# A change to a kernel

A Trainium2 kernel in raw Bass. Each change is traced through the code before it is run; then its result is given, and at the end why.

## The inputs

From the reference program:

~~~python
D_MODEL = 1024
BATCH = 1
SEQ = 256
DEPTH = 2
EPS = 1e-6
HEAD_DIM = 64
ATT_HEADS = 4
ATT_WIDTH = ATT_HEADS * HEAD_DIM
DILATED_PATTERNS = ((128, 1), (512, 4), (2048, 16))
ATT_BLOCK = 128
REL_BUCKETS = 32
REL_MAX_DISTANCE = 2048
GLA_HEADS = 4
GLA_DK = 64
GLA_DV = 128
GLA_RANK = 16
GLA_TAU = 16.0
GLA_CHUNK = 64
CONV_CH = 256
CONV_WIDTH = 3
MIX_WIDTH = ATT_WIDTH + GLA_HEADS * GLA_DV + CONV_CH
SPLIT_SIZES = (ATT_WIDTH, ATT_WIDTH, ATT_WIDTH,
               GLA_HEADS * GLA_DK, GLA_HEADS * GLA_DK,
               GLA_HEADS * GLA_DV, GLA_HEADS * GLA_DV,
               GLA_RANK,
               CONV_CH, CONV_CH, CONV_CH)
IN_COLS = 3 * ATT_WIDTH + 2 * GLA_HEADS * GLA_DK + 2 * GLA_HEADS * GLA_DV + GLA_RANK + 3 * CONV_CH
FFN_DENSE = 2816
N_EXPERTS = 8
TOP_K = 2
FFN_EXPERT = 3584
N_DENSE = (DEPTH + 1) // 2
N_MOE = DEPTH // 2
kernel_name = "hybrid_dilated_gla_shortconv_moe"
_drawn_inputs = setup_inputs
def setup_inputs(seed: int = 0) -> dict:
    key = jax.random.key(seed)
    ks = jax.random.split(key, 20)
    f32 = jnp.float32
    def nrm(k, shape, fan_in):
        return jax.random.normal(k, shape, f32) * fan_in ** -0.5
    def gain(k, shape):
        return 1.0 + 0.02 * jax.random.normal(k, shape, f32)
    return {
        "x": jax.random.normal(ks[0], (BATCH, SEQ, D_MODEL), f32),
        "w_mix_in": nrm(ks[1], (DEPTH, D_MODEL, IN_COLS), D_MODEL),
        "w_mix_out": nrm(ks[2], (DEPTH, MIX_WIDTH, D_MODEL), MIX_WIDTH),
        "g_mix": gain(ks[3], (DEPTH, D_MODEL)),
        "rel_bias": 0.2 * jax.random.normal(ks[4], (REL_BUCKETS, ATT_HEADS), f32),
        "gla_w_gate": nrm(ks[5], (DEPTH, GLA_RANK, GLA_HEADS * GLA_DK), GLA_RANK),
        "gla_b_gate": 0.1 * jax.random.normal(ks[6], (DEPTH, GLA_HEADS * GLA_DK), f32),
        "gla_g_norm": gain(ks[7], (DEPTH, GLA_DV)),
        "conv_w": nrm(ks[8], (DEPTH, CONV_WIDTH, CONV_CH), CONV_WIDTH),
        "g_ffn": gain(ks[9], (DEPTH, D_MODEL)),
        "ffn_w1": nrm(ks[10], (N_DENSE, D_MODEL, FFN_DENSE), D_MODEL),
        "ffn_w3": nrm(ks[11], (N_DENSE, D_MODEL, FFN_DENSE), D_MODEL),
        "ffn_w2": nrm(ks[12], (N_DENSE, FFN_DENSE, D_MODEL), FFN_DENSE),
        "moe_router": nrm(ks[13], (N_MOE, D_MODEL, N_EXPERTS), D_MODEL),
        "moe_w1": nrm(ks[14], (N_MOE, N_EXPERTS, D_MODEL, FFN_EXPERT), D_MODEL),
        "moe_w3": nrm(ks[15], (N_MOE, N_EXPERTS, D_MODEL, FFN_EXPERT), D_MODEL),
        "moe_w2": nrm(ks[16], (N_MOE, N_EXPERTS, FFN_EXPERT, D_MODEL), FFN_EXPERT),
        "g_final": gain(ks[17], (D_MODEL,)),
    }
def setup_inputs(seed=0):
    import zlib
    import numpy as np
    out = dict(_drawn_inputs(seed))
    spreads = {}
    factors = {}
    for name, (base, spread) in spreads.items():
        noise = np.random.default_rng([zlib.crc32(name.encode()), seed]).standard_normal(out[name].shape)
        drawn = base * np.exp(spread * noise) if base else spread * noise
        out[name] = __import__('jax').numpy.asarray(drawn.astype(out[name].dtype))
    for name, factor in factors.items():
        out[name] = (out[name] * factor).astype(out[name].dtype)
    return out
~~~

## The kernel

This version passes the check below. Parts that the changes do not touch are left out, as marked.

~~~python
from contextlib import ExitStack
import numpy as np
import concourse.bass as bass
from concourse import mybir
F32 = mybir.dt.float32
F32R = mybir.dt.float32r
I32 = mybir.dt.int32
U8 = mybir.dt.uint8
ALU = mybir.AluOpType
ACT = mybir.ActivationFunctionType
AX = mybir.AxisListType.X
ds = bass.ds
P = 128
D = 1024
SEQ = 256
NT = SEQ // P
KD = D // P
# ... lines 18 to 24 left out
EXPERTS = 8
F_DENSE = 2816
F_EXPERT = 3584
FC = 512
BLOCK = 2048
LEVELS = 7
GROUPS = 3
CAP = 32 * GROUPS
# ... lines 33 to 37 left out
RING = 18
RING_MORE = 14
PER_EXPERT = 42
PER_SWEEP = PER_EXPERT * EXPERTS
# ... lines 42 to 66 left out
K_ID, K_IOTA, K_DOWN = 0, P, 2 * P
K_SLOT = K_DOWN + 16
K_LEV = K_SLOT + GROUPS + 1
K_COLS = K_LEV + 9 * P
# ... lines 71 to 76 left out
    slot, use, before, count, last = {}, {}, {}, [0] * SLOTS, [None] * SLOTS
# ... lines 78 to 82 left out
        use[n], last[s] = count[s], n
    return slot, use, before
def shape_constants():
# ... lines 86 to 98 left out
    c[:, K_DOWN:K_DOWN + 16] = np.tile(np.arange(EXPERTS, 0, -1), 2)
# ... lines 100 to 111 left out
def trunk(nc, x_in, w_mix_in, w_mix_out, g_mix, rel_bias, gla_w_gate, gla_b_gate, gla_g_norm, conv_w,
# ... lines 113 to 116 left out
    with ctx:
        at = [(nc.sbuf_base + 31) // 32 * 32]
        def place(name, cols, dt=F32, offset=None):
            size = 1 if dt == U8 else 4
            where = at[0] if offset is None else offset
            t = nc.alloc_sbuf_tensor_at(name, [P, cols], dt, offset=where)
            if offset is None:
                at[0] += (cols * size + 31) // 32 * 32
            return t
# ... lines 126 to 130 left out
        x = place("x", NT * D)
        h_at = at[0]
        h = place("h", NT * D)
        f_at = at[0]
        f_hi = place("f_hi", KD * SEQ, F32R)
        f_lo = place("f_lo", KD * SEQ, F32R)
        consts = place("consts", K_COLS - 9 * P)
        sums_at = at[0]
        sums = place("sums", 9 * P, F32R)
# ... lines 140 to 147 stand in the diff
        g_row = place("g_row", D)
        ffn_arena = at[0]
        qT = place("qT", 512)
        kT = place("kT", 512)
# ... lines 152 to 171 left out
        pT = place("pT", 1536, offset=base["qT"])
        mixed = [place(f"mixed{i}", 512, offset=base["bias0"] + 2048 * i) for i in range(3)]
        decays = [decay, place("decay_b", 512, offset=base["bias0"] + 2048 * 3)]
        log_hi = place("log_hi", 512, F32R, offset=cross_at)
        setup_sums = place("setup_sums", 9 * P, offset=base["qT"])
        go = place("go", 1024, offset=base["bias0"] + 4 * 2048)
        z_a = place("z_a", 512, offset=base["bias0"] + 4 * 2048 + 3 * 2048 + 4 * 2048)
        z_b = place("z_b", 512, offset=base["bias0"] + 4 * 2048 + 3 * 2048 + 5 * 2048)
# ... lines 180 to 185 left out
        setup_router = place("setup_router", 64, offset=base["bias0"] + 5 * 2048 + 256)
# ... lines 187 to 195 left out
        xe = place("xe", KD * CAP)
        gate = [place(f"gate{i}", GROUPS * 256) for i in range(2)]
        gT = [place(f"gT{i}", GROUPS * 256, offset=o) for i, o in enumerate((at[0], h_at))]
        at[0] += 4 * GROUPS * 256
        y_hi = place("y_hi", GROUPS * 256, F32R)
        y_lo = place("y_lo", GROUPS * 256, F32R, offset=h_at + 4 * D)
        pickT = place("pickT", GROUPS * SEQ, F32R)
        diag = place("diag", SEQ, F32R)
        pick = place("pick", NT * CAP, F32R, offset=sums_at)
        ones_r = place("ones_r", P, F32R, offset=sums_at + 4 * NT * CAP)
# ... lines 206 to 209 left out
        ring = [place(f"ring{i}", BLOCK, offset=ring_at[i]) for i in range(RING)]
        assert max(mix_end, dense_end, moe_end) <= nc.sbuf_usable_end, (mix_end, dense_end, moe_end)
        xn_hi = place("xn_hi", NT * D, F32R, offset=f_at)
        xn_lo = place("xn_lo", NT * D, F32R, offset=f_at + 4 * NT * D)
        sq, ms, rs = small[:, 0:2], small[:, 2:4], small[:, 4:6]
        sq8, ms8, rs8 = small[:, 8:16], small[:, 16:24], small[:, 24:32]
        top, neg, rsum, rinv = small[:, 32:40], small[:, 40:48], small[:, 48:56], small[:, 56:64]
        power = small[:, 64:72]
        conv_k = small[:, 72:84]
        gnorm = small[:, 84:86]
        logit = small[:, 88:104]
# ... lines 221 to 227 stand in the diff
        most_int = nc.alloc_sbuf_tensor_at("most_int", [P, 8], I32, offset=max(mix_end, dense_end, moe_end) + 256)
        order = nc.alloc_sbuf_tensor_at("order", [P, 8], I32, offset=max(mix_end, dense_end, moe_end) + 256 + 32)
        versus = nc.alloc_sbuf_tensor_at("versus", [P, 64], F32, offset=router_at)[:, 0:49]
        counts, load, rank = small[:, 8:16], small[:, 16:24], small[:, 24:32]
        limit = small[:, 32:40]
        ones = nc.alloc_sbuf_tensor_at("ones", [P, P], F32, offset=max(mix_end, dense_end, moe_end) + 320)
        psum = ctx.enter_context(nc.psum_tensor("psum", [P, 8 * 512], F32))
        bank = [psum[:, 512 * i:512 * (i + 1)] for i in range(8)]
        bias_dram = nc.dram_tensor("bias_by_distance", [P, NH * 512], F32).ap()
        bias_once = nc.dram_tensor("bias_once", [NH, 512], F32).ap()
        def sem(name):
            return ctx.enter_context(nc.semaphore(name))
        raw_full = [sem(f"raw_full{i}") for i in range(SLOTS)]
        hi_ready, lo_ready, block_used = sem("hi_ready"), sem("lo_ready"), sem("block_used")
        raw_first, hi_first, lo_first = sem("raw_first"), sem("hi_first"), sem("lo_first")
        bias_spread, out_half = sem("bias_spread"), sem("out_half")
        warm_set, g_ps = sem("warm_set"), sem("g_ps")
        x_loaded = [sem(f"x_loaded{t}") for t in range(NT)]
        consts_loaded, tables_loaded, params_loaded = sem("consts_loaded"), sem("tables_loaded"), sem("params_loaded")
        hot_loaded, first_gains, gains_loaded = sem("hot_loaded"), sem("first_gains"), sem("gains_loaded")
        gate_loaded = sem("gate_loaded")
        bias_ps, bias_sb, bias_stored, bias_loaded = (sem(n) for n in ("bias_ps", "bias_sb", "bias_stored", "bias_loaded"))
        ones_set, power_set, router_split = sem("ones_set"), sem("power_set"), sem("router_split")
        masks_set, c_ps, c_sb, sums_set = sem("masks_set"), sem("c_ps"), sem("c_sb"), sem("sums_set")
        x_ready, squares, means, roots, h_ready = (sem(n) for n in ("x_ready", "squares", "means", "roots", "h_ready"))
        hT_ps, hT_hi, hT_ready = sem("hT_ps"), sem("hT_hi"), sem("hT_ready")
        q_ps, glr_ps, gq_ps, z_ps = (sem(n) for n in ("q_ps", "glr_ps", "gq_ps", "z_ps"))
        qk_sb, glr_sb, cin_sb, gqk_sb, av_sb, ln_sb = (sem(n) for n in ("qk_sb", "glr_sb", "cin_sb", "gqk_sb", "av_sb", "ln_sb"))
        log_ready, log_cast, log_split = sem("log_ready"), sem("log_cast"), sem("log_split")
        e_ps, decay_sb, level_sb, s_ps, s_sb = (sem(n) for n in ("e_ps", "decay_sb", "level_sb", "s_ps", "s_sb"))
        att_ps, logits_sb, top_sb, exp_sb, prob_ready = (sem(n) for n in ("att_ps", "logits_sb", "top_sb", "exp_sb", "prob_ready"))
        pT_ps, pT_sb, atto_ps = sem("pT_ps"), sem("pT_sb"), sem("atto_ps")
        gv_ps, gv_sb, gr_ps, gr_sb, gr_silu = (sem(n) for n in ("gv_ps", "gv_sb", "gr_ps", "gr_sb", "gr_silu"))
        conv_sb, o_ps, sq8_sb, ms8_sb, rs8_sb, go_sb, go_ps, out_ps = (
            sem(n) for n in ("conv_sb", "o_ps", "sq8_sb", "ms8_sb", "rs8_sb", "go_sb", "go_ps", "out_ps"))
        mix_hi, mix_ready = sem("mix_hi"), sem("mix_ready")
        h1_ps, h3_ps, silu_sb, g_ready, gT_ps, gT_h, gT_ready, y_ps = (
            sem(n) for n in ("h1_ps", "h3_ps", "silu_sb", "g_ready", "gT_ps", "gT_h", "gT_ready", "y_ps"))
        logit_ps, gdiff_sb, gexp_sb, chosen_sb, place_ps, place_sb, count_sb, xn_h, xn_ready = (
            sem(n) for n in ("logit_ps", "gdiff_sb", "gexp_sb", "chosen_sb", "place_ps", "place_sb", "count_sb", "xn_h", "xn_ready"))
        moe_full = [sem(f"moe_full{i}") for i in range(RING)]
        moe_used, e_silu, e_g, e_gT = (sem(n) for n in ("moe_used", "e_silu", "e_g", "e_gT"))
# ... lines 270 to 276 stand in the diff
        act_step, dve_step = sem("act_step"), sem("dve_step")
# ... lines 278 to 285 stand in the diff
            o = 512 * (4, 2)[n % 2]
            return psum[:, o:o + 1024]
        def quarter(f, j, t):
            return f[:, 4 * j * SEQ:4 * (j + 1) * SEQ].rearrange("p (k s) -> p k s", k=4)[:, :, t * P:(t + 1) * P]
# ... lines 290 to 292 left out
        def blocks_done(sweep, p, turn=0):
            return PER_EXPERT * turn + (RING + PER_SWEEP * sweep + 2 * 4 + p + 1)
        def y_count(sweep, e, turn=0):
# ... lines 296 to 312 left out
        def fills(f):
            if f < PER_SWEEP:
                return f // RING + 1
            first = -(-(PER_SWEEP - ring_slot(f)) // RING)
            return first + (f - PER_SWEEP) // RING_MORE + 1
# ... lines 318 to 324 left out
        def _(sp):
            def fill(n, src, rows, cols, turn=0, per=0, uses=0):
# ... lines 327 to 329 left out
                until = None if before is None else sp.lower_val(per * turn + before + 1)
                load = sp.dma_start(dst, src)
                if until is not None:
                    load.wait_op(lo_ready, until, "sem-ge")
# ... lines 334 to 336 left out
            def mixer(l):
                b = BASE[l]
                w = ktiles(w_mix_in[l])
                for i, (c, nc_, k, nk) in enumerate(MIX_IN):
# ... lines 341 to 346 left out
                    if l == 0 and i == 3:
                        sp.dma_start(setup_sums[:], consts_in[:, K_LEV:]).then_inc(tables_loaded, 16)
                        sp.dma_start(consts[:, P:], consts_in[:, P:K_LEV]).then_inc(tables_loaded, 16)
# ... lines 350 to 353 left out
            def dense_chunk(c, turn):
# ... lines 355 to 361 left out
                for k in range(2):
                    rows = ffn_w2[0][ds(turn * FC + (c * FC + 2 * P * k), 2 * P), :]
# ... lines 364 to 374 left out
            def load_up(f, who, turn, j, some=None):
                nk = 1 if j < STEPS - 1 else 2
                cols = 4 * QUARTER[j]
                for b in some or range(KD // nk):
                    to, until = free_slot(f + b, turn)
                    to = to[:].rearrange("p (k i c) -> p k i c", k=nk, i=2)
                    for i, w in enumerate((moe_w1, moe_w3)):
                        src = w[0].rearrange("e (k p) c -> p e k c", p=P)
                        src = src[:, ds(who, 1), nk * b:nk * (b + 1), 1024 * j:1024 * j + cols]
                        sp.dma_start(to[:, :, i, :], src.rearrange("p e k c -> p (e k) c")
                                     ).wait_op(moe_used, until, "sem-ge").then_inc(moe_full[ring_slot(f + b)], 16)
            def load_down(f, who, turn, j):
                w = moe_w2[0].rearrange("e (n p k) d -> n p e k d", p=P, k=2)
                for b in range(QUARTER[j] // 64):
                    to, until = free_slot(f + b, turn)
                    for k in range(2):
                        src = w[4 * j + b, :, ds(who, 1), k, :].rearrange("p e d -> p (e d)")
                        sp.dma_start(to[:, D * k:D * (k + 1)], src
                                     ).wait_op(moe_used, until, "sem-ge").then_inc(moe_full[ring_slot(f + b)], 16)
# ... lines 394 to 423 left out
            for t in range(NT):
                sp.dma_start(x[:, t * D:(t + 1) * D], x_in[0, t * P:(t + 1) * P, :]).then_inc(x_loaded[t], 16)
            sp.dma_start(consts[:, 0:P], consts_in[:, 0:P]).then_inc(consts_loaded, 16)
# ... lines 427 to 444 left out
            for t in range(NT):
                sp.wait_ge(h_ready, 8 + t + 1)
                sp.dma_start(out[0, t * P:(t + 1) * P, :], h[:, t * D:(t + 1) * D]).then_inc(stored, 16)
# ... lines 448 to 511 left out
        def _(act):
            def split(n, turn=0, per=0):
# ... lines 514 to 519 left out
                nc.scalar.copy(whi[w][:, 0:size], raw[s][:, 0:size]).then_inc(hi_ready, 1)
# ... lines 521 to 524 left out
            def turn_hi(i, t):
                for j in range(2):
                    act.wait_ge(hT_ps, 4 * i + 2 * t + j + 1)
                    nc.scalar.copy(quarter(f_hi, j, t), four(bank[2 * t + j])).then_inc(hT_hi, 1)
            step = [0]
            def link(ins):
                step[0] += 1
                ins.then_inc(act_step, 1)
                act.wait_ge(act_step, step[0])
            def mixer(l):
                b = BASE[l]
                act.wait_ge(gr_ps, l + 1)
                nc.scalar.copy(gr[:, 0:512], bank[4][:]).then_inc(gr_sb, 1)
                act.wait_ge(block_used, b + 1)
                nc.scalar.copy(av[:], bank[5][:]).then_inc(av_sb, 1)
                split(b + 6)
                act.wait_ge(block_used, b + 3)
                nc.scalar.copy(gr[:, 512:1024], bank[6][:]).then_inc(gr_sb, 1)
# ... lines 543 to 546 left out
                nc.scalar.copy(glr[0:RANK, :], bank[2][0:RANK, 0:256]).then_inc(glr_sb, 1)
                act.wait_ge(block_used, b + 5)
                nc.scalar.copy(cin[:], bank[3][:]).then_inc(cin_sb, 1)
# ... lines 550 to 553 left out
                nc.scalar.copy(qT[:], bank[0][:]).then_inc(qk_sb, 1)
                act.wait_ge(block_used, b + 7)
                nc.scalar.copy(kT[:], bank[1][:]).then_inc(qk_sb, 1)
# ... lines 557 to 563 left out
                nc.scalar.copy(log_hi[:], log_a[:]).then_inc(log_cast, 1)
                act.wait_ge(gv_ps, l + 1)
                nc.scalar.copy(gv[:, 0:512], bank[5][:]).then_inc(gv_sb, 1)
# ... lines 567 to 575 left out
                nc.scalar.copy(gv[:, 512:1024], bank[6][:]).then_inc(gv_sb, 1)
# ... lines 577 to 590 left out
                nc.scalar.copy(gkT[:], bank[5][:]).then_inc(gqk_sb, 1)
                for j in range(3):
                    act.wait_ge(pT_ps, 3 * l + j + 1)
                    nc.scalar.copy(pT[:, 512 * j:512 * (j + 1)], bank[j][:]).then_inc(pT_sb, 1)
# ... lines 595 to 604 left out
                nc.scalar.copy(f_hi[:, 0:512], bank[0][:]).then_inc(mix_hi, 1)
                act.wait_ge(conv_sb, l + 1)
                nc.scalar.copy(f_hi[:, 512:1024], cy[:]).then_inc(mix_hi, 1)
# ... lines 608 to 635 left out
            def d_gT(c, t, turn=0, width=FC):
                act.wait_ge(gT_ps, 2 * turn + 2 * c + t + 1)
                nc.scalar.copy(gT_hi[t][:, 0:width], bank[2 * t][:, 0:width]).then_inc(gT_h, 1)
# ... lines 639 to 664 left out
                    split(BASE[1] + 4)
                    split(BASE[1] + 5)
            def silu(sweep, j, p, e, turn, n):
                act.wait_ge(moe_used, blocks_done(sweep, p + PER_EXPERT * e, turn))
# ... lines 669 to 677 stand in the diff
                if last:
                    n = groups(sweep, e) - 1
                    act.wait_ge(down_end, sweep + 1)
                    nc.scalar.copy(y_hi[:, 0:256 * n], bank[6][:, 0:256 * n]).then_inc(y_sb, 1)
                    act.wait_ge(moe_used, blocks_done(sweep, PER_EXPERT * e + 33))
                    nc.scalar.copy(y_hi[:, 256 * n:256 * (n + 1)], bank[7][:, 0:256]).then_inc(y_sb, 1)
                    return
                gathered(turn + (EXPERTS * sweep + e + 1))
                act.wait_ge(moe_used, blocks_done(sweep, PER_EXPERT * e + 37, turn))
# ... lines 687 to 693 stand in the diff
                    expert(sweep, 2, turn=e)
                expert(sweep, EXPERTS - 1, last=True)
            for t in range(NT):
                norm_squares(0, t)
            act.wait_ge(raw_first, 16)
            nc.scalar.copy(whi[0][:, 0:1024], raw[raw_slot[0]][:, 0:1024]).then_inc(hi_first, 1)
            turn_hi(0, 0)
            act.wait_ge(raw_full[raw_slot[0]], 16)
            nc.scalar.copy(whi[0][:, 1024:2048], raw[raw_slot[0]][:, 1024:2048]).then_inc(hi_ready, 1)
            turn_hi(0, 1)
            act.wait_ge(bias_ps, 1)
            nc.scalar.copy(setup_bias[0:NH, :], bank[4][0:NH, :]).then_inc(bias_sb, 1)
# ... lines 706 to 712 stand in the diff
            dense_chunk(0)
            dense_chunk(1)
            with act.Fori(0, DENSE_FULL - 3) as c:
                dense_chunk(2, c)
# ... lines 717 to 720 left out
            for t in range(NT):
                nc.scalar.copy(xn_hi[:, t * D:(t + 1) * D], h[:, t * D:(t + 1) * D]).then_inc(xn_h, 1)
# ... lines 723 to 729 left out
            with act.If(count > CAP):
# ... lines 731 to 735 left out
        def _(dve):
            step = [0]
            def link(ins):
                step[0] += 1
                ins.then_inc(dve_step, 1)
                dve.wait_ge(dve_step, step[0])
# ... lines 742 to 747 left out
            def rest(dst, src, hi, sem_in, value, sem_out):
                dve.wait_ge(sem_in, value)
                nc.vector.tensor_tensor(dst, src, hi.bitcast(F32), ALU.subtract).then_inc(sem_out, 1)
            def norm_row(i, t):
                dve.wait_ge(squares, 2 * i + t + 1)
                nc.vector.tensor_scalar(ms[:, t:t + 1], sq[:, t:t + 1], 1.0 / D, EPS, ALU.mult, ALU.add).then_inc(means, 1)
                dve.wait_ge(roots, 2 * i + t + 1)
                if i == 0:
                    dve.wait_ge(g_ps, 1)
                    nc.vector.scalar_tensor_tensor(h[:, t * D:(t + 1) * D], psum[:, 6 * 512:8 * 512], rs[:, t:t + 1],
                                                   x[:, t * D:(t + 1) * D], ALU.mult, ALU.mult).then_inc(h_ready, 1)
                    return
                dve.wait_ge(gains_loaded, 16 * min(i, 4))
                nc.vector.scalar_tensor_tensor(h[:, t * D:(t + 1) * D], x[:, t * D:(t + 1) * D], rs[:, t:t + 1],
                                               g_row[:], ALU.mult, ALU.mult).then_inc(h_ready, 1)
# ... lines 763 to 771 left out
            def mixer(l):
# ... lines 773 to 778 left out
                nc.vector.tensor_scalar(log_a[:], log_a[:], 1.0 / 16.0, None, ALU.mult).then_inc(log_ready, 1)
# ... lines 780 to 783 left out
                for t in range(NT):
# ... lines 785 to 796 left out
                    nc.vector.tensor_scalar(neg[:, NH * t:NH * (t + 1)], top[:, NH * t:NH * (t + 1)], -1.0, None,
                                            ALU.mult).then_inc(top_sb, 1)
# ... lines 799 to 810 left out
                def level_operands(i):
# ... lines 812 to 816 left out
                    nc.vector.tensor_tensor(to[:, :, 0, :], halves(gkT[:], i)[:, :, 0, :], e[:, :, 0, :],
                                            ALU.mult).then_inc(level_sb, 1)
                def level_scores(n):
# ... lines 820 to 827 left out
                    if n == 0:
                        one = ident().rearrange("p (g t) -> p g t", g=1).broadcast_to([P, 8, P])
                        nc.vector.tensor_tensor(dst, src, one, ALU.mult).then_inc(s_sb, 1)
# ... lines 831 to 847 left out
                nc.vector.tensor_tensor(cin[:], cin[:], bank[1][:], ALU.mult).then_inc(c_sb, 1)
# ... lines 849 to 873 left out
                nc.vector.tensor_tensor(cy[:], cy[:], bank[1][:], ALU.mult).then_inc(conv_sb, 1)
# ... lines 875 to 882 left out
                nc.vector.tensor_scalar(ms8, sq8, 1.0 / DV, EPS, ALU.mult, ALU.add).then_inc(ms8_sb, 1)
# ... lines 884 to 914 left out
            def d_mult(c, t, turn=0, width=FC):
# ... lines 916 to 918 left out
                nc.vector.tensor_tensor(gate_out[t][:, 0:width], gate_out[t][:, 0:width], bank[2 * t + 1][:, 0:width],
                                        ALU.mult).then_inc(g_ready, 1)
# ... lines 921 to 924 left out
            def dense_chunk(c, turn=0):
# ... lines 926 to 937 left out
                else:
# ... lines 939 to 942 left out
                    for t in range(NT):
                        dve.wait_ge(y_ps, c + 1) if t == 0 else dve.wait_ge(block_used, BASE[1])
                        for j in range(2):
                            o = D * t + 512 * j
                            ins = nc.vector.tensor_tensor(x[:, o:o + 512], x[:, o:o + 512], bank[4 + 2 * t + j][:],
                                                          ALU.add)
# ... lines 949 to 958 left out
                    split(BASE[1] + 5)
            def pick_rows(who):
                for t in range(NT):
# ... lines 962 to 973 stand in the diff
                        link(nc.vector.scalar_tensor_tensor(second, hot1, -3.0e38, logit, ALU.mult, ALU.add))
                    link(nc.vector.tensor_reduce(m, src.rearrange("p (t e) -> p t e", t=NT), AX, ALU.max))
                    for t in range(NT):
                        o = EXPERTS * t
                        ins = nc.vector.scalar_tensor_tensor(key[:, o:o + EXPERTS], src[:, o:o + EXPERTS], m[:, t:t + 1],
                                                             down, ALU.is_equal, ALU.mult)
                        if t == 0:
                            ins.then_inc(dve_step, 1)
# ... lines 982 to 1002 stand in the diff
                link(nc.vector.tensor_tensor(g2, gexp, g1, ALU.mult))
                for t in range(NT):
                    o = EXPERTS * t
                    link(nc.vector.tensor_scalar(hot2[:, o:o + EXPERTS], hot2[:, o:o + EXPERTS], g2[:, t:t + 1], None,
                                                 ALU.mult))
                for t in range(NT):
                    o = EXPERTS * t
                    link(nc.vector.scalar_tensor_tensor(gates[:, o:o + EXPERTS], hot1[:, o:o + EXPERTS], g1[:, t:t + 1],
                                                        hot2[:, o:o + EXPERTS], ALU.mult, ALU.add))
                order_experts()
                nc.vector.memset(small2[:, 54:55], 0.0).then_inc(added, 1)
            def order_experts():
                n = EXPERTS - 1
                dve.wait_ge(counts_sb, 1)
                link(nc.vector.scalar_tensor_tensor(load, counts, float(EXPERTS), consts[:, K_DOWN:K_DOWN + EXPERTS],
                                                    ALU.mult, ALU.add))
                other = load[:, 1:EXPERTS].rearrange("p (a b) -> p a b", a=1).broadcast_to([P, n, n])
                own = load[:, 1:EXPERTS].rearrange("p (a b) -> p a b", b=1).broadcast_to([P, n, n])
                pairs = versus.rearrange("p (a b) -> p a b", a=n)
                link(nc.vector.tensor_tensor(pairs, other, own, ALU.is_gt))
                link(nc.vector.tensor_reduce(rank[:, 1:EXPERTS], pairs, AX, ALU.add))
                place_ = consts[:, K_IOTA:K_IOTA + n].rearrange("p (a b) -> p a b", b=1).broadcast_to([P, n, n])
                ranks = rank[:, 1:EXPERTS].rearrange("p (a b) -> p a b", a=1).broadcast_to([P, n, n])
                number = consts[:, K_IOTA + 1:K_IOTA + EXPERTS].rearrange("p (a b) -> p a b", a=1)
                link(nc.vector.tensor_tensor(pairs, ranks, place_, ALU.is_equal))
                link(nc.vector.tensor_tensor(pairs, pairs, number.broadcast_to([P, n, n]), ALU.mult))
                link(nc.vector.memset(load, 0.0))
                link(nc.vector.tensor_reduce(load[:, 1:EXPERTS], pairs, AX, ALU.add))
# ... lines 1031 to 1039 left out
                nc.vector.tensor_scalar(most_int[:, 0:1], most, float(CAP), None, ALU.add).then_inc(count_sb, 1)
            def mult(sweep, j, e, turn):
# ... lines 1042 to 1044 left out
                nc.vector.tensor_tensor(hidden_, hidden_, banks(j, rows_)[:, :, q:2 * q], ALU.mult).then_inc(e_g, 1)
# ... lines 1046 to 1064 left out
            def expert(sweep, e, turn=0, last=False):
# ... lines 1066 to 1073 left out
                for j in range(1, STEPS):
                    mult(sweep, j, e, turn)
                if not last:
                    gathered(v + 1)
                picks_turned(sweep, e, v)
                if last:
                    n = 256 * (groups(sweep, e) - 1)
                    rest(y_lo[:, 0:n], bank[6][:, 0:n], y_hi[:, 0:n], y_sb, y_count(sweep, e) + 1, y_split)
                    rest(y_lo[:, n:n + 256], bank[7][:, 0:256], y_hi[:, n:n + 256], y_sb, y_count(sweep, e) + 2, y_split)
                else:
                    n = groups(sweep, e)
                    rest(rows_of(y_lo, n), down_rows(n), rows_of(y_hi, n), y_sb, y_count(sweep, e, turn) + 1, y_split)
                if not last:
                    dve.wait_ge(back_ps, turn + ((EXPERTS - 1) * sweep + e + 1))
                for t in range(NT):
# ... lines 1089 to 1093 left out
                    old = x[:, t * D:(t + 1) * D].rearrange("p (q c) -> p q c", q=4)
                    ins = nc.vector.scalar_tensor_tensor(old, back, gates[:, ds(who + EXPERTS * t, 1)], old,
                                                         ALU.mult, ALU.add)
# ... lines 1097 to 1102 left out
            def sweep_experts(sweep):
                if sweep:
                    for t in range(NT):
                        to = place1[:, EXPERTS * t:EXPERTS * (t + 1)]
# ... lines 1107 to 1113 stand in the diff
                    expert(sweep, 2, turn=e)
                expert(sweep, EXPERTS - 1, last=True)
            nc.vector.memset(ones[:], 1.0).then_inc(ones_set, 1)
            dve.wait_ge(ones_set, 1)
            nc.vector.tensor_copy(warm[:].rearrange("p (n c) -> p n c", n=4),
                                  ones[:].rearrange("p (n c) -> p n c", n=1).broadcast_to([P, 4, P])).then_inc(warm_set, 1)
# ... lines 1120 to 1125 left out
            first = raw[raw_slot[0]]
            dve.wait_ge(hi_first, 1)
            nc.vector.tensor_tensor(wlo[0][:, 0:1024], first[:, 0:1024], whi[0][:, 0:1024].bitcast(F32),
                                    ALU.subtract).then_inc(lo_first, 1)
            dve.wait_ge(hi_ready, 1)
            nc.vector.tensor_tensor(wlo[0][:, 1024:2048], first[:, 1024:2048], whi[0][:, 1024:2048].bitcast(F32),
                                    ALU.subtract).then_inc(lo_ready, 1)
            turn_lo(0, 0)
            turn_lo(0, 1)
# ... lines 1135 to 1141 stand in the diff
            dve.wait_ge(params_loaded, 64)
            nc.vector.tensor_copy(masks[:], setup_masks[:]).then_inc(masks_set, 1)
            dve.wait_ge(tables_loaded, 32)
            nc.vector.tensor_copy(sums[:], setup_sums[:]).then_inc(sums_set, 1)
# ... lines 1146 to 1161 left out
            with dve.If(count > CAP):
# ... lines 1163 to 1170 left out
        def _(pe):
            mm = nc.tensor.matmul
# ... lines 1173 to 1179 left out
            def rows(k, t):
                o = k * SEQ + t * P
                return f_hi[:, o:o + P], f_lo[:, o:o + P]
# ... lines 1183 to 1204 left out
            def by_token_parts(n, nk, cols, t, bk, at_, i):
                o = bank[bk][:, at_:at_ + cols]
                pe.wait_ge(lo_ready, n + 1)
                for k in range(nk):
# ... lines 1209 to 1211 left out
                    mm(o, rows(k, t)[0], w_hi, start=k == 0, stop=False)
                    mm(o, rows(k, t)[0], w_lo, start=False, stop=False)
                pe.wait_ge(hT_ready, 4 * i + 2 * t + 2)
                for k in range(nk):
                    ins = mm(o, rows(k, t)[1], weights(n, k, cols, 0, cols)[0], start=False, stop=k == nk - 1)
                if t == NT - 1:
                    ins.then_inc(block_used, 1)
            def by_token(blocks, cols, t, bk, at_, signal):
                ks = [(n, k) for n, nk in blocks for k in range(nk)]
                for j, (n, k) in enumerate(ks):
# ... lines 1222 to 1224 left out
                    f_h, f_l = rows(j, t)
                    ins = split3(bank[bk][:, at_:at_ + cols], f_h, f_l, w_hi, w_lo, j == 0, j == len(ks) - 1)
                    if t == NT - 1 and k == dict(blocks)[n] - 1:
                        ins.then_inc(block_used, 1)
                if t == 0 and signal is not None:
# ... lines 1230 to 1236 stand in the diff
                mm(bank[4][0:NH, :], setup_rel[0:REL_BUCKETS + 1, 0:NH], setup_hot[0:REL_BUCKETS + 1, :],
                   start=True, stop=True).then_inc(bias_ps, 1)
            def spread_gains():
                pe.wait_ge(first_gains, 16)
                for j in range(2):
                    ins = mm(bank[6 + j][:], ones[0:1, :], g_row[0:1, 512 * j:512 * (j + 1)], start=True, stop=True)
                ins.then_inc(g_ps, 1)
            def warm_up(n):
                for _ in range(n):
                    mm(bank[3][:], warm[:, 0:P], warm[:], start=True, stop=True)
            def first_values():
                def part(t, ks, f, w, first=False, last=False):
                    for k in ks:
                        ins = mm(bank[5][:, 256 * t:256 * (t + 1)], f[:, k * SEQ + t * P:k * SEQ + (t + 1) * P],
                                 w[:, 256 * k:256 * (k + 1)], start=first and k == 0, stop=last and k == KD - 1,
# ... lines 1252 to 1256 left out
                part(0, range(4), f_hi, whi[0], first=True)
# ... lines 1258 to 1269 left out
                for t in range(NT):
                    pe.wait_ge(hT_ready, 2 * t + 2)
# ... lines 1272 to 1481 left out
            def down(y0, g_h, g_l, blocks, first, final, ready, v, signal):
# ... lines 1483 to 1509 left out
            def dense_down(c, t, turn=0):
# ... lines 1511 to 1516 left out
                down(4 + 2 * t, gT_hi[t], gT_lo[t], blocks, c == 0, c == DENSE_FULL, gT_ready,
                     2 * turn + 2 * c + t + 1, y_ps if t == 0 else None)
            def dense_chunk(c, turn=0):
                if c == 0:
                    pe.wait_ge(hT_ready, 6)
# ... lines 1522 to 1527 left out
                if c == 0:
                    pe.wait_ge(hT_ready, 8)
# ... lines 1530 to 1535 left out
                dense_up(c, 1, 1, turn)
                dense_down(c, 0, turn)
                if c == DENSE_FULL:
                    dense_down(c - 1, 1)
# ... lines 1540 to 1560 stand in the diff
            def arrived(f, turn):
                pe.wait_ge(moe_full[ring_slot(f)], 96 * turn + 32 * fills(f))
            def e_up(j, f, turn, rows_, some, n=GROUPS):
                q = QUARTER[j]
                nk = 1 if j < STEPS - 1 else 2
                for b in some:
                    w = ring[ring_slot(f + b)][:].rearrange("p (k i c) -> p k i c", k=nk, i=2)
                    arrived(f + b, turn)
                    for kk in range(nk):
                        k = nk * b + kk
                        for g in range(n):
                            for t in range(4):
                                o = 32 * t
                                ins = mm(banks(j, n)[o:o + 32, g, 0:2 * q].rearrange("p (i b c) -> p i b c", i=2, c=64),
                                         rows_[:, k * CAP + 32 * g:k * CAP + 32 * (g + 1)],
                                         w[:, kk, :, :].rearrange("p i (b t c) -> p i b t c", t=4, c=64)[:, :, :, t, :],
                                         start=k == 0, stop=k == KD - 1)
                    ins.then_inc(moe_used, 1)
# ... lines 1579 to 1642 left out
            def expert(sweep, e, turn=0, last=False):
# ... lines 1644 to 1647 left out
                e_up(1, f, turn, xe, range(0, 8), n)
                e_down(sweep, 0, f + 8, e, turn, n)
                e_up(2, f + 12, turn, xe, range(0, 8), n)
                e_down(sweep, 1, f + 20, e, turn, n)
                e_up(3, f + 24, turn, xe, range(0, 4), n)
                pe.wait_ge(e_gT, STEPS * turn + (STEPS * (EXPERTS * sweep + e) + 3))
                if not last:
                    gather(v + 1)
# ... lines 1656 to 1660 left out
                else:
                    then = groups(sweep, e + 1)
                    pe.wait_ge(xe_act, v + 2)
                    pe.wait_ge(xe_dve, v + 2)
                    pe.wait_ge(pickT_sb, v + 1)
                    e_up(0, f + 32, turn, xe, range(0, 4), then)
                    e_down(sweep, 3, f + 36, e, turn, n)
                    e_up(0, f + 34, turn, xe, range(4, 6), then)
# ... lines 1669 to 1679 stand in the diff
                        expert(sweep, e)
                else:
                    with pe.Fori(0, EXPERTS - 1) as e:
                        expert(sweep, 0, turn=e)
# ... lines 1684 to 1693 left out
                dense_chunk(2, c)
            dense_chunk(DENSE_FULL - 1)
            dense_chunk(DENSE_FULL)
            mixer(1)
# ... lines 1698 to 1724 stand in the diff
            count = pe.value_load(most_int[0:1, 0:1], min_val=0, max_val=SEQ)
            with pe.If(count > CAP):
                for sweep in range(1, SWEEPS):
                    sweep_experts(sweep)
_OUT_SHAPE = (1, SEQ, D)
# ... lines 1730 to 1738 left out
    given.update(conv_w=taps, gla_g_norm=np.asarray(gla_g_norm).T)
    c, m, o = shape_constants()
    given.update(shape_consts=c, shape_masks=m, shape_buckets=o)
# ... lines 1742 to 1751 left out
~~~

## The check

Each version is built for the chip and then run in the instruction-level simulator with its race detector on. The run must end, and the outputs must be finite and agree with the reference within bounds. A version can fail by a data race, a semaphore race, a deadlock, NaN or inf, wrong values, a read of memory that it has not written, or a refusal by the build. The simulator fills memory that was never written with NaN and refuses most reads of bytes that still belong to an earlier tile.

## Change 1, to the kernel above

~~~diff
--- before.py
+++ after.py
@@ -140,8 +140,7 @@
         masks = place("masks", LEVELS * P, U8)
         small = place("small", 224)
         router_at = at[0]
-        router_hi = place("router_hi", 64, F32R)
-        router_lo = place("router_lo", 64, F32R)
+        router = place("router", 16 * KD, F32R)
         arena = at[0]
         gv = place("gv", NT * NH * DV, offset=h_at)
         gr = place("gr", NT * NH * DV, offset=h_at + 4096)
@@ -221,7 +220,9 @@
         hot1, hot2, key, second = small[:, 104:120], small[:, 120:136], small[:, 136:152], small[:, 152:168]
         m1, m2, r1, r2 = small[:, 168:170], small[:, 170:172], small[:, 172:174], small[:, 174:176]
         gdiff, gexp, g1, g2 = small[:, 176:178], small[:, 178:180], small[:, 180:182], small[:, 182:184]
-        chosen = small[:, 184:200]
+        chosen = nc.alloc_sbuf_tensor_at("chosen", [P, 16], F32R, offset=router_at + 256)
+        router_parts = router[:].rearrange("p (k i e) -> p k i e", k=KD, i=2)
+        router_whole = setup_router[:].rearrange("p (k e) -> p k e", k=KD)
         small2 = nc.alloc_sbuf_tensor_at("small2", [P, 64], F32, offset=max(mix_end, dense_end, moe_end))
         assert max(mix_end, dense_end, moe_end) + 64 * 4 + 512 + 64 + 32 <= nc.sbuf_usable_end
         gates, place1, most = small2[:, 0:16], small2[:, 16:32], small2[:, 48:49]
@@ -270,7 +271,7 @@
         pick_sb, xe_ps, xe_act, xe_dve, pickT_sb = (
             sem(n) for n in ("pick_sb", "xe_ps", "xe_act", "xe_dve", "pickT_sb"))
         diag_sb, rows_ps = sem("diag_sb"), sem("rows_ps")
-        counts_sb = sem("counts_sb")
+        counts_ps, counts_sb = sem("counts_ps"), sem("counts_sb")
         down_end, last_back = sem("down_end"), sem("last_back")
         y_sb, y_split, back_ps, added = (sem(n) for n in ("y_sb", "y_split", "back_ps", "added"))
         rel_set = sem("rel_set")
@@ -278,8 +279,6 @@
         stored = sem("stored")
         def ident():
             return consts[:, K_ID:K_ID + P]
-        def until_now():
-            return sums[:, (LEVELS + 1) * P:(LEVELS + 2) * P].bitcast(F32)
         def halves(tile_, i):
             return tile_.rearrange("p (n two h) -> p n two h", two=2, h=1 << i)
         def level_banks(n):
@@ -669,9 +668,9 @@
                 q = QUARTER[j]
                 nc.scalar.activation(by_group(gate[j % 2][:], q, n), banks(j, n)[:, :, 0:q], ACT.Silu
                                      ).then_inc(e_silu, 1)
-            def gathered(v):
+            def gathered(v, first=0):
                 act.wait_ge(xe_ps, 2 * v + 1)
-                nc.scalar.copy(xe[:, 0:4 * CAP], bank[0][:, 0:4 * CAP]).then_inc(xe_act, 1)
+                nc.scalar.copy(xe[:, 0:4 * CAP], bank[first][:, 0:4 * CAP]).then_inc(xe_act, 1)
             def expert(sweep, e, turn=0, last=False):
                 for j, p in enumerate((-1, 7, 19, 27)):
                     silu(sweep, j, p, e, turn, groups(sweep, e))
@@ -687,7 +686,7 @@
                 n = groups(sweep, e)
                 nc.scalar.copy(rows_of(y_hi, n), down_rows(n)).then_inc(y_sb, 1)
             def sweep_experts(sweep):
-                gathered(EXPERTS * sweep)
+                gathered(EXPERTS * sweep, 3)
                 expert(sweep, 0)
                 expert(sweep, 1)
                 with act.Fori(0, EXPERTS - 3) as e:
@@ -706,7 +705,7 @@
             split(1)
             split(2)
             act.wait_ge(params_loaded, 64)
-            nc.scalar.copy(router_hi[:], setup_router[:]).then_inc(router_split, 1)
+            nc.scalar.copy(router_parts[:, :, 0, :], router_whole).then_inc(router_split, 1)
             for k in range(3, 6):
                 split(k)
             mixer(0)
@@ -962,12 +961,15 @@
                     ins = nc.vector.tensor_scalar(pick[:, CAP * t:CAP * (t + 1)], consts[:, K_IOTA:K_IOTA + CAP],
                                                   place1[:, ds(who + EXPERTS * t, 1)], None, ALU.is_equal)
                 ins.then_inc(pick_sb, 1)
-            def gathered(v):
+            def gathered(v, first=0):
                 dve.wait_ge(xe_ps, 2 * v + 2)
-                nc.vector.tensor_copy(xe[:, 4 * CAP:8 * CAP], bank[1][:, 0:4 * CAP]).then_inc(xe_dve, 1)
+                nc.vector.tensor_copy(xe[:, 4 * CAP:8 * CAP], bank[first + 1][:, 0:4 * CAP]).then_inc(xe_dve, 1)
             def route():
                 dve.wait_ge(logit_ps, 1)
-                link(nc.vector.tensor_copy(logit, bank[4][:, 0:16]))
+                parts = bank[4][:, 0:64].rearrange("p (t i e) -> p t i e", t=NT, i=4)
+                link(nc.vector.tensor_copy(second.rearrange("p (t e) -> p t e", t=NT), parts[:, :, 1, :]))
+                link(nc.vector.tensor_tensor(logit.rearrange("p (t e) -> p t e", t=NT),
+                                             second.rearrange("p (t e) -> p t e", t=NT), parts[:, :, 0, :], ALU.add))
                 down = consts[:, K_DOWN:K_DOWN + EXPERTS]
                 for src, m, r, hot in ((logit, m1, r1, hot1), (second, m2, r2, hot2)):
                     if src is second:
@@ -982,21 +984,24 @@
                             step[0] += 1
                     link(ins)
                     link(nc.vector.tensor_reduce(r, key.rearrange("p (t e) -> p t e", t=NT), AX, ALU.max))
-                    for t in range(NT):
-                        o = EXPERTS * t
-                        link(nc.vector.tensor_scalar(hot[:, o:o + EXPERTS], down, r[:, t:t + 1], None, ALU.is_equal))
+                    downs = consts[:, K_DOWN:K_DOWN + 2 * EXPERTS].rearrange("p (t e) -> p t e", t=NT)
+                    link(nc.vector.tensor_tensor(hot.rearrange("p (t e) -> p t e", t=NT), downs,
+                                                 r.rearrange("p (t e) -> p t e", e=1).broadcast_to([P, NT, EXPERTS]),
+                                                 ALU.is_equal))
+                nc.vector.tensor_tensor(chosen[:], hot1, hot2, ALU.add).then_inc(chosen_sb, 1)
                 nc.vector.tensor_tensor(gdiff, m2, m1, ALU.subtract).then_inc(gdiff_sb, 1)
-                nc.vector.tensor_tensor(chosen, hot1, hot2, ALU.add).then_inc(chosen_sb, 1)
-                rest(xn_lo[:, 0:D], h[:, 0:D], xn_hi[:, 0:D], xn_h, 1, xn_ready)
                 dve.wait_ge(place_ps, 1)
                 dve.wait_ge(chosen_sb, 1)
-                link(nc.vector.tensor_tensor(place1, chosen, bank[5][:, 0:16], ALU.mult))
+                link(nc.vector.tensor_tensor(place1, chosen[:].bitcast(F32), bank[5][:, 0:16], ALU.mult))
                 link(nc.vector.tensor_scalar(place1, place1, -1.0, None, ALU.add))
                 pick_rows(0)
-                rest(xn_lo[:, D:2 * D], h[:, D:2 * D], xn_hi[:, D:2 * D], xn_h, 2, xn_ready)
-                nc.vector.tensor_copy(counts, bank[5][:, 16:24]).then_inc(counts_sb, 1)
+                for t in range(NT):
+                    rest(xn_lo[:, D * t:D * (t + 1)], h[:, D * t:D * (t + 1)], xn_hi[:, D * t:D * (t + 1)], xn_h, t + 1,
+                         xn_ready)
+                dve.wait_ge(counts_ps, 1)
+                nc.vector.tensor_copy(counts, bank[7][:, 0:8]).then_inc(counts_sb, 1)
                 nc.vector.tensor_copy(ones_r[:], ones[:])
-                gathered(0)
+                gathered(0, 3)
                 dve.wait_ge(gexp_sb, 1)
                 link(nc.vector.tensor_scalar(g1, gexp, 1.0, None, ALU.add))
                 link(nc.vector.reciprocal(g1, g1))
@@ -1107,7 +1112,7 @@
                         link(nc.vector.tensor_tensor(to, to, limit, ALU.subtract) if sweep == 1 else
                              nc.vector.tensor_scalar(to, to, -float(CAP), None, ALU.add))
                     pick_rows(0)
-                    gathered(EXPERTS * sweep)
+                    gathered(EXPERTS * sweep, 3)
                 expert(sweep, 0)
                 expert(sweep, 1)
                 with dve.Fori(0, EXPERTS - 3) as e:
@@ -1135,7 +1140,7 @@
             split(1)
             split(2)
             dve.wait_ge(router_split, 1)
-            nc.vector.tensor_tensor(router_lo[:], setup_router[:], router_hi[:].bitcast(F32),
+            nc.vector.tensor_tensor(router_parts[:, :, 1, :], router_whole, router_parts[:, :, 0, :].bitcast(F32),
                                     ALU.subtract).then_inc(router_split, 1)
             for k in range(3, 6):
                 split(k)
@@ -1230,7 +1235,7 @@
                     ins.then_inc(signal, 1)
             def keep_warm(n):
                 for _ in range(n):
-                    mm(bank[6][:, 0:256], ident(), consts[:, 0:256], start=True, stop=True)
+                    mm(bank[6][:], sums[:, 4 * P:5 * P], sums[:, 5 * P:9 * P], start=True, stop=True)
             def bias_by_distance():
                 pe.wait_ge(hot_loaded, 32)
                 pe.wait_ge(rel_set, 1)
@@ -1540,21 +1545,21 @@
                     dense_turn(c, 1)
                     turn_rows(2, 0)
                     dense_down(c, 1)
-            def gather(v):
+            def gather(v, first=0):
                 def part(k, xn, t, start, stop):
                     a = t * D + k * P
-                    return mm(bank[k // 4][:, k % 4 * CAP:(k % 4 + 1) * CAP], xn[:, a:a + P],
+                    return mm(bank[first + k // 4][:, k % 4 * CAP:(k % 4 + 1) * CAP], xn[:, a:a + P],
                               pick[:, CAP * t:CAP * (t + 1)], start=start, stop=stop, skip_group_check=True)
                 pe.wait_ge(pick_sb, v + 1)
                 for k in range(KD):
                     for t in range(NT):
                         part(k, xn_hi, t, k % 4 == 0 and t == 0, False)
-                pe.wait_ge(xn_ready, 2)
-                for k in range(KD):
-                    for t in range(NT):
+                for t in range(NT):
+                    pe.wait_ge(xn_ready, t + 1)
+                    for k in range(KD):
                         ins = part(k, xn_lo, t, False, k % 4 == 3 and t == NT - 1)
-                    if k % 4 == 3:
-                        ins.then_inc(xe_ps, 1)
+                        if t and k % 4 == 3:
+                            ins.then_inc(xe_ps, 1)
             def turn_places(v):
                 pe.wait_ge(diag_sb, v + 1)
                 mm(bank[2][:, 0:SEQ], ones_r[:], diag[:], start=True, stop=True).then_inc(rows_ps, 1)
@@ -1669,11 +1674,12 @@
                     scatter(sweep, e, turn, v)
                     e_up(0, f + 34, turn, xe, range(6, 8), then)
             def sweep_experts(sweep):
-                gather(EXPERTS * sweep)
+                gather(EXPERTS * sweep, 3)
                 f = PER_SWEEP * sweep
                 pe.wait_ge(xe_act, EXPERTS * sweep + 1)
+                e_up(0, f, 0, xe, range(0, 4))
                 pe.wait_ge(xe_dve, EXPERTS * sweep + 1)
-                e_up(0, f, 0, xe, range(0, 8))
+                e_up(0, f, 0, xe, range(4, 8))
                 pe.wait_ge(counts_sb, 1)
                 if sweep == 0:
                     for e in range(EXPERTS - 1):
@@ -1698,27 +1704,30 @@
             pe.wait_ge(router_split, 2)
             for t in range(NT):
                 if t:
-                    keep_warm(4)
                     turn_rows(3, t)
-                o = bank[4][:, 8 * t:8 * t + 8]
+                    keep_warm(1)
+                o = bank[4][:, 32 * t:32 * t + 16]
                 for k in range(KD):
                     if k % 4 == 0:
                         pe.wait_ge(hT_hi, 12 + 2 * t + k // 4 + 1)
-                    mm(o, rows(k, t)[0], router_hi[:, 8 * k:8 * k + 8], start=k == 0, stop=False)
-                    mm(o, rows(k, t)[0], router_lo[:, 8 * k:8 * k + 8], start=False, stop=False)
-                pe.wait_ge(hT_ready, 12 + 2 * t + 2)
+                    mm(o, rows(k, t)[0], router[:, 16 * k:16 * k + 16], start=k == 0, stop=False)
+                    keep_warm(1 if t == 0 or k == 3 else 0)
                 for k in range(KD):
-                    ins = mm(o, rows(k, t)[1], router_hi[:, 8 * k:8 * k + 8], start=False, stop=k == KD - 1)
+                    if k % 4 == 0:
+                        pe.wait_ge(hT_ready, 12 + 2 * t + k // 4 + 1)
+                    ins = mm(o[:, 0:8], rows(k, t)[1], router[:, 16 * k:16 * k + 8], start=False, stop=k == KD - 1)
+                    keep_warm(1 if t == 0 and k % 2 == 0 else 0)
             ins.then_inc(logit_ps, 1)
-            keep_warm(3)
+            keep_warm(10)
             pe.wait_ge(chosen_sb, 1)
-            until = until_now()
-            mm(bank[5][:, 0:8], until, chosen[:, 0:8], start=True, stop=True)
-            mm(bank[5][:, 8:16], ones[:], chosen[:, 0:8], start=True, stop=False)
-            mm(bank[5][:, 8:16], until, chosen[:, 8:16], start=False, stop=True)
-            mm(bank[5][:, 16:24], ones[:], chosen[:, 0:8], start=True, stop=False)
-            mm(bank[5][:, 16:24], ones[:], chosen[:, 8:16], start=False, stop=True).then_inc(place_ps, 1)
-            keep_warm(1)
+            after, until = sums[:, LEVELS * P:(LEVELS + 1) * P], sums[:, (LEVELS + 1) * P:(LEVELS + 2) * P]
+            mm(bank[5][:, 0:16], until, chosen[:], start=True, stop=False)
+            mm(bank[5][:, 8:16], until, chosen[:, 0:8], start=False, stop=False)
+            mm(bank[5][:, 8:16], after, chosen[:, 0:8], start=False, stop=True).then_inc(place_ps, 1)
+            for t in range(NT):
+                ins = mm(bank[7][:, 0:8], ones[:], chosen[:, 8 * t:8 * t + 8].bitcast(F32), start=t == 0, stop=t == NT - 1)
+            ins.then_inc(counts_ps, 1)
+            keep_warm(2)
             pe.wait_ge(xn_h, 2)
             sweep_experts(0)
             pe.wait_ge(count_sb, 1)
~~~

### Trace

**Step 1. The hunks in order.**
- Placement: `router_hi` and `router_lo` (64 columns each) become `router`, 128 F32R columns.
- `chosen` moves from `small` to F32R at `router_at + 256`. Two views, `router_parts` and `router_whole`, are added.
- Semaphore `counts_ps` is added and `until_now` is removed.
- ACT `gathered(v, first)` reads `bank[first]`, with 3 at the start of a sweep.
- ACT's router split writes `router_parts[:, :, 0, :]`.
- DVE `gathered` reads `bank[first + 1]`, which is bank 4 at the start of a sweep.
- `route` sums two logit parts from bank 4, builds `hot` in one instruction, writes `chosen` before `gdiff`, and runs both `xn_lo` halves after `pick_rows(0)`. The counts come from bank 7.
- DVE's sweep start passes 3, and its router split writes part 1.
- `keep_warm` reads `sums` and writes all of bank 6.
- `gather` gets a bank offset, and its low pass is ordered by t.
- PE `sweep_experts` splits the first `e_up` around `xe_dve`.
- The PE router uses 16-wide products, more `keep_warm`, and new place and count products.

**Step 2. Space and aliases at `router_at`.** Old: 2·64·4 = 512 bytes. New: 16·8·4 = 512 bytes, so `arena` stays put. `chosen` covers bytes 256 to 319, which are router columns 64 to 79 (k=4). DVE writes it after `dve.wait_ge(logit_ps, 1)`, and that increment is on the last router matmul. Matmuls complete in program order, so all router reads are over. `versus` spans bytes 0 to 255 and does not touch `chosen`.

**Step 3. The router split.** ACT writes [P, 8, 8] with row step 16, from a [P, 8, 8] view. DVE waits `router_split` 1, subtracts part 0 and writes part 1. PE waits `router_split` 2. Columns 16k..16k+7 are high and 16k+8..16k+15 are low. Every column is written before PE reads it.

**Step 4. Logit arithmetic.** For t=0, `o` is columns 0:16, and for t=1 columns 32:48. The 16-wide product puts hi·hi in the first eight and hi·lo in the next eight. The second loop adds lo·hi to `o[:, 0:8]`. `parts` has e=8 and i=4, so i=0 and i=1 select columns 32t+0..7 and 32t+8..15. Their sum holds the same three terms as before. The t=1 start clears bits over bank 4, not data, and t=0 has finished. The copy and the add each take one PSUM input, and `second` is written before it is read through `link`.

**Step 5. Do the sub-range groups leave something open?** Columns 8:16 never receive a matmul with `stop=True`, and in bank 5 columns 0:8 do not either. The Trainium skill's PSUM page says `last_mm` behaves like no flag, so the values are right. The accumulating matmuls address columns already opened by the wider start. `skip_group_check=True` is absent here, and how the group check treats a narrower stop is not printed. This remains a residual risk, not a finding.

**Step 6. Waits of the split low loop.** At t=0 the values are `hT_ready` 13 and 14; at t=1 they are 15 and 16. `turn_lo` produces one per quarter, and k=0..3 needs only quarter 0. The final wait for 16 also covers DVE's read of bank 3, the transpose bank for t=1, j=1. That closes the reuse of bank 3 by the gather.

**Step 7. `keep_warm` operands.** It reads `sums` bytes 2048 to 4607. `pick` takes bytes 0 to 767 and `ones_r` 768 to 1279, so neither DVE write meets it. Index 8 of `sums` was already read here by `until_now`; indices 4 to 7 would matter only if an omitted placement overlaid them, and none is printed. The operands are [P, 128] and [P, 512] F32R, one bank of output.

**Step 8. Does `keep_warm` meet a reader of bank 6?** Dense outputs for t=1 are in banks 6 and 7, and the mixer's may be too. Formerly the first `keep_warm` followed `hT_ready` 14. Now the first follows `hT_hi` 13. If DVE adds the mixer's t=1 output after `norm_row(3, 0)` but before `turn_lo(3, 0)`, the new write would be unordered with that read. The mixer's tail (884 to 914) is left out, so its banks and order cannot be stated. This is the largest opening, though unproved.

**Step 9. `hot` and `chosen`.** `downs` uses both tiled copies of 8..1, and `r` is broadcast over e from [P, 2]. The result equals the two old instructions. `chosen` follows a linked `hot2`, and its values 0, 1 or 2 are exact in F32R. Both readers wait: PE on `chosen_sb`, DVE on `chosen_sb` before `place1`.

**Step 10. Place products.** Columns 0:8 receive until·c0. Columns 8:16 receive until·c1 + until·c0 + after·c0. The old value was until·c1 + ones·c0, so matrix 7 must be the strict complement of matrix 8. Its construction is omitted; the name and the matching pair agree with that. The first start sets bits for all 16 columns, so the later two products accumulate. `place_ps` is on the last.

**Step 11. Counts.** Bank 7 gets ones·c0 with start, then ones·c1, both operands fp32. DVE waits `counts_ps` 1 and copies columns 0:8. PE reaches this increment without any DVE action after `chosen_sb`, so no cycle appears. Bank 5 is no longer read once `place1` is made, and `pick_sb` orders the gather after that.

**Step 12. Gather order.** High terms start at k=0 and k=4 with t=0 for banks 3 and 4. Low terms at t=0 wait `xn_ready` 1, and at t=1 wait 2. `xe_ps` rises at t=1, k=3 and k=7, giving 1 and 2, as ACT (2·0+1) and DVE (2·0+2) expect. `xn_lo` aliases `f_lo`; DVE writes it after `logit_ps`, when all router reads are complete. For v=1 and v=7 the default banks 0 and 1 agree on all three engines.

**Step 13. The early `e_up`.** After `xe_act` 1, k=0..3 read only `xe[:, 0:4·CAP]`, ACT's half. Does its output meet DVE's read of bank 4? `banks` is omitted. In an ordinary expert, `gather(v+1)` writes banks 0 and 1 right after `e_up(3, …)`, whose output is still to be read by SiLU. Steps 1 and 3 therefore lie elsewhere, and steps 0 and 2 fit banks 0 to 2, one per group at 2q = 512. Then the early products avoid 3 and 4. k=4..7 and all of `e_up(1)` follow `xe_dve`.

**Step 14. Later sweeps.** `gather(8, 3)` waits `pick_sb` 9. DVE issues `pick_rows(0)` after the last expert's multiplies and adds, and its queue is strict FIFO. The multiplies follow the SiLU reads of the odd banks. ACT and DVE both pass 3 for the same v.

**Step 15. Weighing.** No printed line gives a certain fault. The riskiest new accesses are the earlier write of bank 6 (step 8) and the early `e_up(0)` beside DVE's bank 4 copy. The latter is closed by the split at `pe.wait_ge(xe_dve, …)` together with the bank layout inferred in step 13. The forecast is a pass; a race on bank 6 is the likeliest alternative.

Verdict before the run: it passes the check (chance of passing: 71 in 100).

### Result

The version passed the check. It also gave the right result on a Trainium2 chip.

## Why change 1 passed

A near version failed with a data race:

~~~text
PsumBankConflict: PSUM bank conflict (core 0): DVE READ(psum) and the earlier PE WRITE(psum) both use PSUM bank 1, partitions 0-31, and nothing orders them: the earlier instruction is PE instruction #2564 and engine DVE is only synchronized with PE instructions through #2559.
Prior Instruction I-9635 :  PE Matmult out=[dt.float32@psum_set+512:[[4096, 32], [1, 512]]] in=[dt.float32@ring0_132_set:[[2048, 128], [256, 8], [1, 64]], dt.float32@xe_121_set+32:[[768, 128], [1, 32]]] start_tensor_calc=True stop_tensor_calc=False tile_size=(128, 32) tile_position=(0, 0) 
[cut]
~~~

From that version to this one:

~~~diff
--- before.py
+++ after.py
@@ -669,7 +669,7 @@
                 nc.scalar.activation(by_group(gate[j % 2][:], q, n), banks(j, n)[:, :, 0:q], ACT.Silu
                                      ).then_inc(e_silu, 1)
-            def gathered(v):
+            def gathered(v, first=0):
                 act.wait_ge(xe_ps, 2 * v + 1)
-                nc.scalar.copy(xe[:, 0:4 * CAP], bank[0][:, 0:4 * CAP]).then_inc(xe_act, 1)
+                nc.scalar.copy(xe[:, 0:4 * CAP], bank[first][:, 0:4 * CAP]).then_inc(xe_act, 1)
             def expert(sweep, e, turn=0, last=False):
                 for j, p in enumerate((-1, 7, 19, 27)):
@@ -687,5 +687,5 @@
                 nc.scalar.copy(rows_of(y_hi, n), down_rows(n)).then_inc(y_sb, 1)
             def sweep_experts(sweep):
-                gathered(EXPERTS * sweep)
+                gathered(EXPERTS * sweep, 3)
                 expert(sweep, 0)
                 expert(sweep, 1)
@@ -962,7 +962,7 @@
                                                   place1[:, ds(who + EXPERTS * t, 1)], None, ALU.is_equal)
                 ins.then_inc(pick_sb, 1)
-            def gathered(v):
+            def gathered(v, first=0):
                 dve.wait_ge(xe_ps, 2 * v + 2)
-                nc.vector.tensor_copy(xe[:, 4 * CAP:8 * CAP], bank[1][:, 0:4 * CAP]).then_inc(xe_dve, 1)
+                nc.vector.tensor_copy(xe[:, 4 * CAP:8 * CAP], bank[first + 1][:, 0:4 * CAP]).then_inc(xe_dve, 1)
             def route():
                 dve.wait_ge(logit_ps, 1)
@@ -1002,5 +1002,5 @@
                 nc.vector.tensor_copy(counts, bank[7][:, 0:8]).then_inc(counts_sb, 1)
                 nc.vector.tensor_copy(ones_r[:], ones[:])
-                gathered(0)
+                gathered(0, 3)
                 dve.wait_ge(gexp_sb, 1)
                 link(nc.vector.tensor_scalar(g1, gexp, 1.0, None, ALU.add))
@@ -1113,5 +1113,5 @@
                              nc.vector.tensor_scalar(to, to, -float(CAP), None, ALU.add))
                     pick_rows(0)
-                    gathered(EXPERTS * sweep)
+                    gathered(EXPERTS * sweep, 3)
                 expert(sweep, 0)
                 expert(sweep, 1)
@@ -1546,8 +1546,8 @@
                     turn_rows(2, 0)
                     dense_down(c, 1)
-            def gather(v):
+            def gather(v, first=0):
                 def part(k, xn, t, start, stop):
                     a = t * D + k * P
-                    return mm(bank[k // 4][:, k % 4 * CAP:(k % 4 + 1) * CAP], xn[:, a:a + P],
+                    return mm(bank[first + k // 4][:, k % 4 * CAP:(k % 4 + 1) * CAP], xn[:, a:a + P],
                               pick[:, CAP * t:CAP * (t + 1)], start=start, stop=stop, skip_group_check=True)
                 pe.wait_ge(pick_sb, v + 1)
@@ -1675,5 +1675,5 @@
                     e_up(0, f + 34, turn, xe, range(6, 8), then)
             def sweep_experts(sweep):
-                gather(EXPERTS * sweep)
+                gather(EXPERTS * sweep, 3)
                 f = PER_SWEEP * sweep
                 pe.wait_ge(xe_act, EXPERTS * sweep + 1)
~~~

The riskiest place is the split in PE's `sweep_experts`. `e_up(0, f, 0, xe, range(0, 4))` now runs after `xe_act` alone, before `pe.wait_ge(xe_dve, EXPERTS * sweep + 1)`, so DVE may still be copying its half of the gather out of PSUM.

What keeps this right is `gather(EXPERTS * sweep, 3)`, with the matching 3 in the three `gathered` calls at a sweep's start, one on ACT and two on DVE. The gather lands in banks 3 and 4, and DVE reads `bank[first + 1]`, bank 4.

The near version gathered into banks 0 and 1. Its message names a PE write at `psum_set+512`, which is bank 1, with `ring0` and `xe_121_set+32` as operands and a start flag: `e_up` step 0, k = 0, g = 1, rows 0-31. The DVE read is not printed as an instruction; it is likely `bank[1][:, 0:4 * CAP]`. DVE had PE's progress only through #2559, likely the second `xe_ps` increment. The write is #2564, which fits four g = 0 products and then the first of g = 1.

The rule is in the message and in the Trainium skill's PSUM page: two engines must not use one bank and quadrant unordered, whichever columns they touch.

The trace in hindsight. The forecast was right. Step 13 decided it, but by inference, since `banks` is omitted. The message confirms bank 1 for step 0, g = 1; the placement of steps 1, 2 and 3 stays inferred. Step 9 is false in "its values 0, 1 or 2": `second` gets -3.0e38 at the first choice, so `hot1` and `hot2` never coincide and `chosen` holds 0 or 1. The pass settles for the checker the doubts of step 5 (narrower stops), step 7 (`sums` contents), step 8 (bank 6) and step 10 (matrix 7). Steps 8, 10, 13 and 14 leaned on left-out lines. The trace never closed the gather's write of bank 4 against `route` reading the logits there; the linked reads before `pick_sb`, which `gather` awaits, close it. Step 8's suspicion about bank 6 is not a fault the simulator finds in the passing version.

To carry over. When a wait for one of two PSUM readers is moved below some matmuls, list the banks those matmuls write and check that the reader no longer awaited uses none of them. If a bank offset provides that, check it in the producer and in every reader.
